# A change to a kernel

A Trainium2 kernel in raw Bass. Each change is traced through the code before it is run; then its result is given, and at the end why.

## The inputs

From the reference program:

~~~python
D_MODEL = 1024
BATCH = 1
SEQ = 256
DEPTH = 1
GRID_W = 64
MEM_LEN = 256
HG_HEADS = 8
HG_DIM = 128
HG_WIDTH = HG_HEADS * HG_DIM
HG_CHUNK = 64
NA_HEADS = 8
NA_DIM = 64
NA_WIDTH = NA_HEADS * NA_DIM
NA_KH = 8
NA_KW = 16
CA_HEADS = 4
CA_DIM = 128
CA_WIDTH = CA_HEADS * CA_DIM
N_BRANCH = 3
D_FF = 2816
CONV_W = 3
EPS = 1e-6
F_FLOOR = 1e-12
MASK_NEG = -1e30
IN_SIZES = (HG_WIDTH,) * 5 + (NA_WIDTH,) * 3 + (CA_WIDTH,) + (D_MODEL,) * N_BRANCH
IN_COLS = sum(IN_SIZES)
DEPTH_2 = 2
N_MIXERS = 2
N_RWKV_LAYERS = (DEPTH_2 + 1) // 2
N_GMLP_LAYERS = DEPTH_2 // 2
N_MEM = 256
RWKV_HEAD = 64
RWKV_HEADS = D_MODEL // RWKV_HEAD
LORA_DECAY = 64
LORA_AAA = 64
LORA_GATE = 160
GN_EPS = 64e-5
GMLP_CHUNK = 128
GMLP_WIDTH = 2 * D_MODEL
GMLP_GROUP_DIM = 128
GMLP_GROUPS = GMLP_WIDTH // GMLP_GROUP_DIM
XATTN_HEADS = 4
XATTN_HEAD_DIM = D_MODEL // XATTN_HEADS
RMS_EPS = 1e-6
_drawn_inputs = setup_inputs
def setup_inputs(seed=0):
    out = dict(first_inputs(seed))
    for name, value in second_inputs(seed + 1).items():
        if name != "x":
            out[name + "_2"] = value
    return out
def setup_inputs(seed=0):
    import zlib
    import numpy as np
    out = dict(_drawn_inputs(seed))
    spreads = {}
    factors = {'norm_mix': 3.487,
     'hg_gnorm': 4.847,
     'na_rpb': 3.557,
     'mem_norm': 8.0,
     'conv_b': 5.129,
     'mem_norm_2': 6.436,
     'xattn_norm_2': 8.0,
     'rwkv_w1_2': 4.467,
     'rwkv_w2_2': 4.595,
     'rwkv_k_k_2': 3.447,
     'rwkv_ln_b_2': 8.0,
     'gmlp_v_norm_2': 6.969,
     'ffn2_norm_2': 3.661,
     'gmlp_b_s_2': 2.883}
    for name, (base, spread) in spreads.items():
        noise = np.random.default_rng([zlib.crc32(name.encode()), seed]).standard_normal(out[name].shape)
        drawn = base * np.exp(spread * noise) if base else spread * noise
        out[name] = __import__('jax').numpy.asarray(drawn.astype(out[name].dtype))
    for name, factor in factors.items():
        out[name] = (out[name] * factor).astype(out[name].dtype)
    return out
~~~

## The kernel

This version passes the check below. Parts that the changes do not touch are left out, as marked.

~~~python
from contextlib import ExitStack
import numpy as np
import concourse.bass as bass
from concourse import mybir
F32 = mybir.dt.float32
F32R = mybir.dt.float32r
I32 = mybir.dt.int32
ALU = mybir.AluOpType
ACT = mybir.ActivationFunctionType
AX = mybir.AxisListType.X
P = 128
D = 1024
KT = D // P
T = 256
TB = T // P
FF = 2816
FIT = FF // 256
HT = FF // P
FP = KT * T
HG_H, HG_D = 8, 128
NA_H, NA_D, NA_COLS, NA_WIN = 8, 64, 64, 16
CA_H, CA_D = 4, 128
XA_H, XA_D = 4, 256
RW_H, RW_D, CH = 16, 64, 64
# ... lines 25 to 31 left out
LEVELS = (32, 16, 8, 4, 2, 1)
BANKS = 4
# ... lines 34 to 72 left out
SEG, BLK = {}, {}
_seg = _blk = 0
for _name, _banks, _blocks in SEGMENTS:
    SEG[_name], BLK[_name] = _seg, _blk
# ... lines 77 to 101 left out
class Half:
    def __init__(self, whole, part):
        self.whole, self.part = whole, part
    def __getitem__(self, at):
        rows, cols = at
        first, last = cols.start or 0, FP if cols.stop is None else cols.stop
# ... lines 108 to 126 left out
def build(nc, a):
    ctx = ExitStack()
    with ctx:
# ... lines 130 to 132 left out
        def both(name, pages=1):
            at = -(-nc.sbuf_base // 32) * 32
            plain = sb(name, [P, pages * FP])
# ... lines 136 to 150 left out
        t.page = [t.pages[:, i * FP:(i + 1) * FP] for i in range(N_PAGES)]
# ... lines 152 to 159 left out
        t.ps = ctx.enter_context(nc.psum_tensor("ps", [P, 8, 512], F32))
# ... lines 161 to 178 left out
def cst(t, name, rows=P):
# ... lines 180 to 182 left out
def par(t, name, i=0, n=1):
# ... lines 184 to 187 left out
def load_program(sp, a, t, s):
    def load(n, slot, first=False):
# ... lines 190 to 193 left out
    half = FP // 2
# ... lines 195 to 200 left out
    load(1, 1, first=True)
    sp.dma_start(t.x[:], a.x_t).then_inc(s["x_in"], 16)
    sp.dma_start(t.const[:, P:N_CONST], a.consts[:, P:N_CONST]).then_inc(s["consts_in"], 16)
    def bias(n):
        row, h = n // NA_H, n % NA_H
        part = slice(NA_COLS * (1 - row % 2), NA_COLS * (2 - row % 2))
        dst = t.page[14 + row // 2][part, :].rearrange("p (h r c) -> p h r c", h=NA_H, r=4)
# ... lines 208 to 223 left out
def tensor_program(pe, t, s):
    ps = t.ps
    def split_mm(out, w, act, start, stop, weights_move=False):
        for q, (x, y) in enumerate(((0, 0), (0, 1), (1, 0))):
            left, right = (act[y], w[x]) if weights_move else (w[x], act[y])
            mm = pe.matmul(out, left, right, start=start and q == 0, stop=stop and q == 2, skip_group_check=True)
        return mm
    def idle_products(bank, count, fresh=True):
# ... lines 232 to 240 left out
    def up_piece(n, bank, b, hf, act, name=None, at_=None):
        if hf == 0:
            bank_free(n)
        w = piece(b, hf) if at_ is None else piece(*at_)
        for kk in range(4):
            k = 4 * hf + kk
            operand_part(name, k)
            for j in range(2):
                cols = slice(kk * 256 + j * P, kk * 256 + (j + 1) * P)
                mm = split_mm(ps[:, bank, j * T:(j + 1) * T], [x[:, cols] for x in w],
                              [x[:, k * T:(k + 1) * T] for x in act],
                              start=hf == 0 and j == 0 and kk == 0, stop=k == KT - 1)
        mm.then_inc(s["piece_done"], 1)
    def token_piece(n, bank, b, hf, act, name=None):
# ... lines 255 to 279 left out
    def up_block(n, bank, b, act, name=None, between=lambda: None):
        for hf in range(2):
# ... lines 282 to 284 left out
    def wide_block(n, bank, b, name=None, between=lambda: None):
        bank_free(n + 1)
        for hf in range(2):
# ... lines 288 to 305 left out
    def token_block(n, bank, b, act, name=None):
        for hf in range(2):
            token_piece(n, bank, b, hf, act, name)
    def half_project(seg, act, first, count=2):
# ... lines 310 to 318 left out
    def project(seg, act, first=0, n=4, groups=1, token=False, name=None):
        n0, b0 = SEG[seg] + first, BLK[seg] + first
        body = token_block if token else up_block
        if groups > 1:
            with pe.Fori(0, groups) as i:
                for k in range(n):
                    body(i * n + (n0 + k), (n0 + k) % BANKS, At(i * n + (b0 + k), b0 + k), act)
            return
        for k in range(n):
            body(n0 + k, (n0 + k) % BANKS, b0 + k, act, None if k else name)
# ... lines 329 to 334 left out
        parts, bank = norm_partial(t, name), 6 if name == "mem2" else 4
# ... lines 336 to 345 left out
    def ffn(f, seg, name):
# ... lines 347 to 362 left out
        for bank in range(4, 8):
# ... lines 364 to 379 left out
        last = b + 3 * FIT - 1
# ... lines 381 to 434 left out
    def attention(head, between, ahead):
        def scores(heads):
            made = [(g, head(g)) for g in heads]
# ... lines 438 to 456 left out
        def mix(heads):
            made = [(g, head(g)) for g in heads]
            for g, a in made:
                if a.mix_ready:
                    pe.wait_ge(s["u_evac"], a.mix_ready)
# ... lines 462 to 486 left out
    half = FP // 2
# ... lines 488 to 500 left out
        a.rows = slice(0, P)
# ... lines 502 to 528 left out
        at_ = WOVEN + k // 2
# ... lines 530 to 538 left out
    def scores_free(i):
# ... lines 540 to 543 left out
        last = i - 4 if i < 16 else 2 * i - 19
        if last < 4:
            pe.wait_ge(s["hg_taken"], last + 1)
        else:
            pe.wait_ge(s["hg_kept"], last - 3)
    def step_scores(i):
        level, hh = HG_STEPS[i]
        keys, queries = hg_buf(t, i)
        if level == "same":
            pe.wait_ge(s["hg_ksum"], 1)
            pe.wait_ge(s["u_evac"], SEG["w_in"] + 12)
# ... lines 555 to 571 left out
        at_ = step_block(i)
# ... lines 573 to 612 left out
    for hf in range(2):
        w = piece(b, hf)
        for kk in range(4):
            k = 4 * hf + kk
            for bank, name, part in ((4, "rw_w", 0), (5, "rw_a", 0), (6, "rw_g", 1)):
                cols = slice(kk * 256 + part * P, kk * 256 + (part + 1) * P)
                mm = split_mm(ps[:, bank, 0:T], [x[:, cols] for x in w],
                              [x[:, k * T:(k + 1) * T] for x in mix_parts(t, name)], start=k == 0, stop=k == KT - 1)
        mm.then_inc(s["piece_done"], 1)
    w = piece(b + 1, 0)
    for k in range(KT):
        mm = split_mm(ps[:, 7, 0:T], [x[:, k * P:(k + 1) * P] for x in w],
                      [x[:, k * T:(k + 1) * T] for x in mix_parts(t, "rw_g")], start=k == 0, stop=k == KT - 1)
    mm.then_inc(s["piece_done"], 1)
    def read_block(k):
        n, b = SEG["rw_r"] + k, BLK["rw_r"] + 1 + k
        for hf in range(2):
            at_ = (BLK["rw_r"] + hf, 1 - hf) if k == 0 else (b, hf)
            up_piece(n, n % BANKS, b, hf, mix_parts(t, "rw_r"), None if k else "rw_r", at_)
# ... lines 632 to 661 left out
    project("mem2_v", mem2, n=1, token=True)
    for q in range(4):
        pe.wait_ge(s["rw_bonus_in"], q + 1)
        if q == 0:
            pe.wait_ge(s["lora_out"], 9)
        pe.matmul(ps[:, 4 + q, :], cst(t, "head_ones"), t.work[:, q * 512:(q + 1) * 512],
                  start=True, stop=True).then_inc(s["rw_bonus_sum"], 1)
    token_pair("mem2_v", mem2, 1)
    def turn_tokens(q):
# ... lines 671 to 698 stand in the diff
    rows = (slice(0, CH), slice(CH, P))
    def home(c, par):
        return rows[par if c % 2 else 1 - par]
    AR = t.pages[:, 3 * FP:11 * FP].rearrange("p (k n) -> p k n", k=2)
    def chunk_units(g):
        for u in range(4):
            for par, tok in enumerate(halves(2 * g + u // 2, u % 2)):
                for e in range(2):
                    yield u, par, tok, e
    def joint_matrices(g, left):
        bank = 4 * (g % 2) + 2
        for u, par, tok, e in chunk_units(g):
            made = ps[rows[par], bank + e, :].rearrange("p (k n) -> p k n", k=2)[:, :, u * CH:(u + 1) * CH]
# ... lines 712 to 728 stand in the diff
        pe.wait_ge(s["rw_plain"], reads_taken(g))
        joint_matrices(g, K).then_inc(s["rw_kp"], 1)
    def crossed():
        for u in range(4):
            for turn in range(2):
# ... lines 734 to 743 stand in the diff
        bank, y, inv = 4 * (g % 2) + 2, rw_product(t, g), rw_inverse(t, g)
        for u in range(4):
            for first in range(2):
                for turned in range(2):
                    for par, e in ((0, first), (1, 1 - first)):
                        across = rows[1 - par]
                        at_, x = (4 * e + u) * CH, e * 512 + 256 + u * CH
                        made, kept = y[across, at_:at_ + CH], inv[across, x:x + CH]
                        left, right = (made, kept) if turned else (kept, made)
                        mm = pe.matmul(ps[rows[par ^ turned], bank + turned, (4 * e + u) * CH:(4 * e + u + 1) * CH],
                                       left, right, start=True, stop=True)
        mm.then_inc(s["rw_z"], 1)
    def invert_last(g):
        bank, y, inv = 4 * (g % 2) + 2, rw_product(t, g), rw_inverse(t, g)
        for b in range(2):
            for e in range(2):
                for par in range(2):
                    for odd in range(2):
                        u, across = 2 * odd + b, rows[1 - par]
                        at_, x, out_ = (4 * e + u) * CH, e * 512 + 256 + u * CH, (2 * e + b) * CH
# ... lines 764 to 800 stand in the diff
    def used(b, c, e):
        at_ = b * D + scan_col(c, e)
        return slice(at_, at_ + CH)
    def rhs_at(n_, c):
        at_ = n_ * P + c % 4 // 2 * CH
        return slice(at_, at_ + CH)
    def value_part(n_, c, e, start):
        par, b = n_ % 2, n_ // 2
        return pe.matmul(ps[home(c, par), 2 * (c // 4) + e, rhs_at(n_, c)], unit(RW_M(t), c, e, b)[rows[par]],
# ... lines 810 to 828 left out
    def state_part(n_, p):
        par, b = n_ % 2, n_ // 2
        pe.wait_ge(s[f"rw_s{p}"], n_)
        for c in stream(p):
            tok = halves(c, b)[par]
            for e in range(2):
                mm = pe.matmul(ps[home(c, par), 2 * p + e, rhs_at(n_, c)], A[rows[e], tok],
# ... lines 836 to 838 left out
    def solve(n_, p):
        par, b = n_ % 2, n_ // 2
        pe.wait_ge(s[f"rw_rhs_sb{p}"], n_ + 1)
        for h in range(2):
            for e in range(2):
                for odd in range(2):
                    c = 4 * p + 2 * h + odd
                    at_, out_ = p * 256 + e * P + h * CH, 256 + (2 * e + h) * CH
                    mm = pe.matmul(ps[rows[par], 4 + 2 * p + odd, out_:out_ + CH], rw_turned(t, c, e, b)[home(c, par)],
# ... lines 848 to 851 left out
        par, b = n_ % 2, n_ // 2
# ... lines 853 to 860 left out
    def read(n_, c, e, left, right):
        key = (c // 2, e)
        at_ = c % 2 * T + n_ * CH
        mm = pe.matmul(ps[rows[e], c // 2, at_:at_ + CH], left, right, start=key not in begun, stop=False,
# ... lines 865 to 867 left out
    def read_tokens(half_, turn):
        for b in range(TB):
            for source, matrix in ((vt, RW_RK(t)), (usb, RW_RB(t))):
# ... lines 871 to 877 left out
    def read_state(n_):
        for c in range(KT):
            for e in range(2):
                mm = read(n_, c, e, rw_state(t, n_)[rows[e], c * CH:(c + 1) * CH],
                          R[rows[e], halves(c, n_ // 2)[n_ % 2]])
# ... lines 883 to 888 stand in the diff
        key_part(0, p)
    pe.wait_ge(s["rw_phase"], 1)
    value_parts(1).then_inc(s["rw_phase"], 1)
    for n_ in range(NCH):
        for p in range(2):
# ... lines 894 to 906 left out
        mm = read_state(n_)
# ... lines 908 to 923 left out
    project("rw_o", (t.page_r[10], t.page_r[7]), name="rw_o")
    def memory_heads(i):
        g0 = NA_H + CA_H + XA_H * i
        def scores(h):
            pe.wait_ge(s["u_evac"], SEG[f"xq{i}"] + h + 1)
# ... lines 929 to 934 left out
        def turn(h):
            pe.wait_ge(s["att_prob"], g0 + h + 1)
            if h >= 2:
                pe.wait_ge(s["att_turned_sb"], g0 + h - 1)
# ... lines 939 to 943 left out
        def mix(h):
            pe.wait_ge(s["att_turned_sb"], g0 + h + 1)
            if h >= 2:
                pe.wait_ge(s["att_low"], g0 + h - 1)
# ... lines 948 to 994 left out
    for first in range(0, 8, 2):
# ... lines 996 to 1036 left out
        mm = pe.matmul(ps[:, 4, 0:T], cst(t, "ones"), final_partial(t, q), start=q == 0, stop=q == 3)
# ... lines 1038 to 1040 left out
        self.number, self.first = number, first
# ... lines 1042 to 1054 left out
    page = HIDDEN_PAGES[min(f, 2)][k // 4]
    return t.page_r[page][:, k % 4 * 2 * T:(k % 4 + 1) * 2 * T]
def hidden_pair(t, f, st):
    page = HIDDEN_PAGES[min(f, 2)][st // 2]
    both = t.page_r[page][:, st % 2 * 4 * T:(st % 2 + 1) * 4 * T].rearrange("p (k a t) -> p k a t", a=2, t=T)
# ... lines 1060 to 1064 left out
def mix_parts(t, name):
    i = mix_slot(name)
    return t.page_r[10 + i], t.page_r[1 + i]
# ... lines 1068 to 1075 left out
HG_STEPS = [(level, hh) for level in ("same", 64, *LEVELS, 128) for hh in range(2)]
# ... lines 1077 to 1086 left out
def split_pair(t, first, second, m):
    base = t.pages[:, first:first + m]
    return bass.AP(tensor=base.tensor, offset=base.offset,
                   ap=[list(base.ap[0]), [2 * m, 512 // m], [second - first + m, 2], [1, m]])
def strided_pair(t, first, second):
    base = t.pages[:, first:first + 1]
    return bass.AP(tensor=base.tensor, offset=base.offset, ap=[list(base.ap[0]), [second - first, 2], [2, 512]])
# ... lines 1094 to 1113 left out
def memory_bank(i, kind, h):
    free = [(SEG[f"xo{i}"] + k) % BANKS for k in range(BANKS)]
    return {"score": (4, 5, free[0], free[1]), "turned": (6, free[2]) * 2, "out": (7, free[3]) * 2}[kind][h]
def att_turned(t, g):
    return t.page[13][:, 1024 + (g % 2) * 512:1024 + (g % 2 + 1) * 512]
def inv_at(g, lv):
    return lv * 2 + (g // 2 * 2 * (len(LEVELS) - 1) + g % 2)
# ... lines 1121 to 1124 left out
def kept_at(g, lv):
    return lv * 2 + (g // 2 * 2 * (len(LEVELS) - 2) + g % 2)
def unit(page, c, e, b):
    at = (c // 2 * 8 + e * 4 + c % 2 * 2 + b) * CH
    return page[:, at:at + CH]
def group(page, g):
    return page[:, g * 512:(g + 1) * 512]
# ... lines 1132 to 1140 stand in the diff
    return group(t.sq[:, :], g % 2)
# ... lines 1142 to 1148 stand in the diff
def rw_rhs(t):
    return t.page[9][:, 0:1024]
def rw_state(t, n):
    return t.page[11][:, (n - 1) * 512:n * 512]
def used_pairs(t, rows, b, p):
    at = b * D + p * 512
# ... lines 1155 to 1161 left out
def norm_table(t, s):
    x, h, seg = t.x[:, :], t.h[:, :], SEG
    low = Half(t.norm[:, :], 1)
    up = lambda n, f: (s["x_up"], 4 * f + 2, 2)
    rows = {
        "mem": (t.page[0], (s["mem_in"], 16, 0), ("mem_norm", 0), t.page[1]),
        "mix0": (x, (s["x_in"], 16, 0), ("norm_mix", 0), low),
        "ffn0": (x, (s["u_evac"], seg["w_out"] + 2, 2), ("norm_ffn", 0), h),
# ... lines 1170 to 1172 left out
        "x0": (x, (s["u_evac"], seg["rw_o"] + 2, 2), ("xattn_norm_2", 0), h),
        "ffn2": (x, (s["u_evac"], seg["xo0"] + 2, 2), ("ffn2_norm_2", 0), h),
        "ffn3": (x, (s["x_up"], 8 + 2, 2), ("ffn1_norm_2", 8), h),
        "mix2": (x, (s["x_up"], 12 + 2, 2), ("mix_norm_2", 8), low),
        "x1": (x, (s["u_evac"], seg["gm_o"] + 2, 2), ("xattn_norm_2", 8), h),
        "ffn4": (x, (s["u_evac"], seg["xo1"] + 2, 2), ("ffn2_norm_2", 8), h),
# ... lines 1179 to 1185 left out
def scalar_program(act, a, t, s):
    ps = t.ps
# ... lines 1188 to 1190 left out
    def high(b, halves=(0, 1)):
        b0 = block0(b) + AHEAD
        if isinstance(b, int) and b0 >= N_BLK:
            return
        b = b + AHEAD
        act.wait_ge(s["raw_in"][b0 % 2], (b0 // 2 + 1) * 16 if isinstance(b, int) else b * 8 + (16 - b0 % 2 * 8))
        for hf in halves:
            if not isinstance(b, int) or b0 >= 2:
                act.wait_ge(s["piece_done"], b * 2 + (hf - 3))
            f(t.wh[(2 * b0 + hf) % PIECE_SLOTS][:], t.raw[b0 % 2][:, hf * 1024:(hf + 1) * 1024],
              ACT.Copy).then_inc(s["high_done"], 1)
    def highs(seg, first=0, n=4):
        for k in range(n):
            high(BLK[seg] + first + k)
    def operand_high(name, src, dst, ready, width=512):
        for q in range(4):
            c = slice(q * width, (q + 1) * width)
            ready(q)
            f(dst[:, c], src[:, c], ACT.Copy).then_inc(s["op_high"], 1)
    def operand_quarter(name, src, dst, q, ready=None):
        c = slice(q * 512, (q + 1) * 512)
        act.wait_ge(s[ready or name], q + 1)
        f(dst[:, c], src[:, c], ACT.Copy).then_inc(s["op_high"], 1)
    def norm_squares(name, dst, halves=(0, 1)):
        i = NORM[name]
        src, (sem, first, step), _, _ = norms[name]
        if i:
            act.wait_ge(s["norm_part"], 2 * i)
        for hf in halves:
            act.wait_ge(sem, first + step * hf)
            c = slice(hf * 1024, (hf + 1) * 1024)
            f(dst[:, c], src[:, c], ACT.Square).then_inc(s["norm_sq"], 1)
    def log_root(dst, src, scale, col, var_read):
        f(dst, src, ACT.Ln, scale=scale, bias=t.stat[:, col:col + 1]).then_inc(s[var_read], 1)
# ... lines 1225 to 1233 left out
    def joint_root(name):
        log, inv, var, log2, std = fin_tiles(t)
# ... lines 1236 to 1238 left out
        f(log, ps[:, 4, 0:T], ACT.Ln, scale=1.0 / D, bias=eps).then_inc(s["fin_log"], 1)
        log_root(mem2_rstd(t), ps[:, 6, 0:T], 1.0 / D, COL_EPS, "norm_var")
        act.wait_ge(s["fin_log"], 1)
        f(inv, log, ACT.Exp, scale=-1.0).then_inc(s["fin_inv"], 1)
# ... lines 1243 to 1246 left out
        f(log2, var, ACT.Ln, scale=1.0 / D, bias=eps).then_inc(s["fin_log2"], 1)
# ... lines 1248 to 1255 left out
        src, (sem, first, step), gain, _ = norms[name]
# ... lines 1257 to 1271 left out
    def take(n, bank, b, dst, func=ACT.Copy):
        act.wait_ge(s["piece_done"], b * 2 + 2)
        src = ps[:, bank, :]
        if len(dst.shape) == 3:
            src = src.rearrange("p (b c) -> p b c", b=dst.shape[1])
        f(dst, src, func).then_inc(s["u_evac"], 1)
    def take_pair(n, b, page, col):
        act.wait_ge(s["piece_done"], 2 * b + 4)
        for tb in range(TB):
            f(page[:, tb * D + col:tb * D + col + 512], ps[:, (n + tb) % BANKS, :], ACT.Copy).then_inc(s["u_evac"], 1)
    def take_run(seg, page, first=0, n=4, func=ACT.Copy):
# ... lines 1283 to 1286 left out
    def take_groups(seg, page0, first, groups, func=ACT.Copy):
# ... lines 1288 to 1294 left out
    def take_tokens(seg, region, width, first=0, n=4, func=ACT.Copy):
        for k in range(n):
            high(BLK[seg] + first + k)
            dst = region.rearrange("p (b c) -> p b c", b=TB)[:, :, k * 256:(k + 1) * 256]
            take(SEG[seg] + first + k, (SEG[seg] + first + k) % BANKS, BLK[seg] + first + k, dst, func)
    def attention(scale, dst, between, ahead):
# ... lines 1301 to 1311 left out
        def turned(g):
# ... lines 1313 to 1315 left out
            to, made = (x.rearrange("p (n q) -> p n q", q=P) for x in (att_turned(t, g), ps[:, 6, :]))
            f(to, made[:, :, ::-1] if g < NA_H else made, ACT.Copy).then_inc(s["att_turned_sb"], 1)
        def out_high(g, heads):
            act.wait_ge(s["att_out"], g + heads)
            f(dst(g)[0], ps[:, 7, 0:T], ACT.Copy).then_inc(s["att_high"], heads)
# ... lines 1321 to 1340 left out
    for q in range(4):
# ... lines 1342 to 1347 left out
        if q == 1:
            act.wait_ge(s["first_in"], 16)
            f(t.wh[0][:], t.raw[0][:, 0:1024], ACT.Copy).then_inc(s["high_done"], 1)
# ... lines 1351 to 1390 left out
    for at_ in range(8):
# ... lines 1392 to 1397 left out
    for at_ in (12, 13):
# ... lines 1399 to 1407 left out
        page, k = (t.page[4], t.page[8], t.page[9], t.page[2])[at_ // 4 - 6], at_ % 4
# ... lines 1409 to 1433 left out
    def take_scores(i):
        level, hh = HG_STEPS[i]
# ... lines 1436 to 1449 left out
        else:
            for par, rows in enumerate(halves):
                dst = t.page[14][rows, hh * 1024:(hh + 1) * 1024].rearrange("p (n c) -> p n c", c=P)
# ... lines 1453 to 1457 left out
        for par, rows in enumerate(halves):
# ... lines 1459 to 1476 left out
        at_ = step_block(i)
# ... lines 1478 to 1521 left out
    def hidden_high(fi, st, k):
        act.wait_ge(s["hidden_made"], st + (fi * FIT + 1))
        f(hidden_parts(t, k)[0], t.work[:, k * 512:(k + 1) * 512], ACT.Copy).then_inc(s["hidden_high"], 1)
    def ffn(fi, seg, early, late, prev=None, end=lambda *step: None):
# ... lines 1526 to 1535 left out
        def two_steps(i, first=False):
            for k in range(2):
# ... lines 1538 to 1540 left out
                last = isinstance(i, int) and i == trips - 1
# ... lines 1542 to 1567 left out
        two_steps(0, first=True)
# ... lines 1569 to 1572 left out
    def conv_middle(st, tile, k, half):
        act.wait_ge(s["u_evac"], st * 2 + (SEG["ffn0"] + half + 1))
# ... lines 1575 to 1593 left out
    def swiglu(fi, seg, prev=None, first=3, then=None):
        n0, b = SEG[seg], BLK[seg]
        late_norm(seg, prev, range(first, 4))
        def crossed(dst, bank, b_):
            act.wait_ge(s["piece_done"], 2 * b_ + 2)
            f(dst.rearrange("p (n t) -> p n t", n=2), ps[:, bank:bank + 2, T:2 * T], ACT.Copy).then_inc(s["crossed"], 1)
        def hidden_high(st):
            act.wait_ge(s["hidden_made"], st + (fi * FIT + 1))
            f(hidden_pair(t, fi, st)[0], tiles(t.work[:, st % 2 * 512:(st % 2 + 1) * 512], 2),
              ACT.Copy).then_inc(s["hidden_high"], 1)
# ... lines 1604 to 1632 left out
    def blocks(seg, page, first, n=1):
        take_run(seg, page[:, first * 512:], first, n)
    def memory_values(first, n=2):
# ... lines 1636 to 1660 left out
    def take_read(k):
        n = SEG["rw_r"] + k
        act.wait_ge(s["piece_done"], 2 * (BLK["rw_r"] + 1 + k) + (1 if k == 0 else 2))
        f(t.page[7][:, k * 512:(k + 1) * 512], ps[:, n % BANKS, :], ACT.Copy).then_inc(s["u_evac"], 1)
# ... lines 1665 to 1683 left out
    f(t.page[3], t.page[3], ACT.Exp, scale=-RATE).then_inc(s["rw_exp"], 1)
    f(t.page[11], t.page[2], ACT.Exp, scale=RATE).then_inc(s["rw_exp"], 1)
    f(t.page[2], t.page[2], ACT.Exp, scale=-RATE).then_inc(s["rw_exp"], 1)
# ... lines 1687 to 1701 left out
    f(t.page[13][:, 0:1024].rearrange("p (a b) -> p a b", a=2), ps[:, 4:6, :], ACT.Copy)
    f(t.page[13][:, 1024:].rearrange("p (a b) -> p a b", a=2), ps[:, 6:8, :], ACT.Copy).then_inc(s["lora_out"], 1)
    mixed_high("rw_v")
    memory_values(1, 1)
    for q in range(4):
        c = slice(q * 512, (q + 1) * 512)
        act.wait_ge(s["rw_bonus_sum"], q + 1)
        f(t.page[0][:, c], ps[:, 4 + q, :], ACT.Copy).then_inc(s["rw_bonus_sb"], 1)
    highs("mem2_v", 1, 2)
    take_pair(SEG["mem2_v"] + 1, BLK["mem2_v"] + 1, t.page[15], 512)
    def take_turned(first, n):
        for q in range(first, first + n):
# ... lines 1714 to 1748 stand in the diff
            act.wait_ge(s["rw_rhs1"], n_)
        else:
            act.wait_ge(s["rw_phase"], 2)
        f(rw_rhs(t)[:, 256:512].rearrange("p (e n) -> p e n", e=2), ps[:, 2:4, n_ * P:(n_ + 1) * P],
          ACT.Copy, scale=-1.0).then_inc(s["rw_rhs_sb1"], 1)
        act.wait_ge(s["rw_u1"], n_ + 1)
        f(used_pairs(t, po, b, 1), made_pairs(t, po, 1), ACT.Copy).then_inc(s["rw_u_sb1"], 1)
# ... lines 1756 to 1771 left out
    def memory_heads(i):
        g0 = NA_H + CA_H + XA_H * i
        def exp(h):
            act.wait_ge(s["att_max"], g0 + h + 1)
# ... lines 1776 to 1780 left out
        def turned(h):
            act.wait_ge(s["att_turned"], g0 + h + 1)
            f(memory_turned(t, h), ps[:, memory_bank(i, "turned", h), :], ACT.Copy).then_inc(s["att_turned_sb"], 1)
        def out(h):
            act.wait_ge(s["att_out"], g0 + h + 1)
            f(memory_out(t, h)[0], ps[:, memory_bank(i, "out", h), :], ACT.Copy).then_inc(s["att_high"], 1)
# ... lines 1787 to 1789 left out
        turned(0)
        exp(2)
        turned(1)
        exp(3)
        out(0)
        turned(2)
        out(1)
        turned(3)
# ... lines 1798 to 1813 left out
    f(t.stat[:, 44:46], ps[:, 5, 0:TB], ACT.Ln, scale=1.0 / D, bias=t.stat[:, COL_EPS:COL_EPS + 1]).then_inc(s["gm_root"], 1)
# ... lines 1815 to 1817 left out
    def gate_gelu(k):
        c = slice(k * 512, (k + 1) * 512)
        act.wait_ge(s["u_evac"], (SEG["gm_u"] + k if k < 2 else SEG["gm_w"] + k - 2) + 1)
# ... lines 1821 to 1824 left out
    for k in range(4):
# ... lines 1826 to 1828 left out
        for b in range(TB):
            f(t.page[2 + b][:, c], ps[:, (n + b) % BANKS, :], ACT.Gelu_apprx_tanh,
              scale=t.stat[:, 44 + b:45 + b]).then_inc(s["u_evac"], 1)
        act.wait_ge(s["u_evac"], n + 2)
# ... lines 1833 to 1840 left out
    for q in range(4):
        c = slice(q * 512, (q + 1) * 512)
        f(t.page[3][:, c], t.page[3][:, c], ACT.Copy, scale=t.stat[:, 35:36]).then_inc(s["gm_vout1"], 1)
    def gated_high(q):
        page, c = q // 4, slice(q % 4 * 512, (q % 4 + 1) * 512)
        act.wait_ge(s["gm_mixed"], q + 1)
        f(t.page_r[10 + page][:, c], t.page[7 + page][:, c], ACT.Copy).then_inc(s["op_high"], 1)
    high(BLK["gm_w"])
    gate_gelu(2)
    for k, behind in enumerate(MIX_BEHIND):
# ... lines 1851 to 1864 left out
def vector_program(dve, t, s):
    ps = t.ps
    norms = norm_table(t, s)
    link = Link(dve, s["dve_chain"])
    ts, tt, stt = dve.tensor_scalar, dve.tensor_tensor, dve.scalar_tensor_tensor
    def low(b, halves=(0, 1)):
        b0 = block0(b) + AHEAD
        if isinstance(b, int) and b0 >= N_BLK:
            return
        b = b + AHEAD
        for hf in halves:
            i = (2 * b0 + hf) % PIECE_SLOTS
            dve.wait_ge(s["high_done"], b * 2 + (hf + 1))
            tt(t.wl[i][:], t.raw[b0 % 2][:, hf * 1024:(hf + 1) * 1024], t.wh[i][:].bitcast(F32),
               ALU.subtract).then_inc(s["low_done"], 1)
    def lows(seg, first=0, n=4):
        for k in range(n):
            low(BLK[seg] + first + k)
# ... lines 1883 to 1886 left out
    def operand_low(name, src, high, dst, width=512):
        for q in range(4):
            c = slice(q * width, (q + 1) * width)
            dve.wait_ge(s["op_high"], 4 * OPERAND[name] + q + 1)
            tt(dst[:, c], src[:, c], high[:, c].bitcast(F32), ALU.subtract).then_inc(s["op_low"], 1)
    def operand_quarter(name, src, high, dst, q):
        c = slice(q * 512, (q + 1) * 512)
        dve.wait_ge(s["op_high"], 4 * OPERAND[name] + q + 1)
        tt(dst[:, c], src[:, c], high[:, c].bitcast(F32), ALU.subtract).then_inc(s["op_low"], 1)
    def norm_parts(name, squares, halves=(0, 1)):
        parts = norm_partial(t, name)
        def made(ins, hf):
            if hf == 0:
                ins.then_inc(s["norm_part"], 1)
                return
            link(ins)
            tt(parts[:, 0:T], parts[:, 0:T], parts[:, T:2 * T], ALU.add).then_inc(s["norm_part"], 1)
        for hf in halves:
# ... lines 1905 to 1913 left out
    def norm_scale(name, rstd=None):
        src, _, gain, dst = norms[name]
# ... lines 1916 to 1948 left out
    def residual(seg, first=0, n=4, then=None):
        for k in range(first, first + n):
# ... lines 1951 to 1957 left out
            tt(t.x[:, c], ps[:, n_ % BANKS, :], t.x[:, c], ALU.add).then_inc(s["u_evac"], 1)
# ... lines 1959 to 1969 left out
    def attention(scale, dst, piece, behind):
        def pre(g):
            st = (g % 2) * 8
            blocks = lambda ap: ap.rearrange("p (b m) -> p b m", b=TB)
            src, drawn = blocks(ps[:, 4 + g % 2, :]), scale(g)
            dve.wait_ge(s["att_scores"], g + 1)
            if g < NA_H:
# ... lines 1977 to 1980 left out
                made, drawn = blocks(att_buf(t, g)), 1.0
# ... lines 1982 to 2088 left out
    def running_keys(d):
        dve.wait_ge(s["hg_log"], 2 * d + 2)
        dst = t.page[(7, 3)[d]]
# ... lines 2092 to 2120 left out
    def expo(i):
        level, hh = HG_STEPS[i]
        half = slice(hh * 1024, (hh + 1) * 1024)
# ... lines 2124 to 2172 left out
    def gated(m):
        seg, gate = (("na_o", 8), ("ca_o", 9))[m // 2]
        dve.wait_ge(s["att_gates"], m // 2 + 1)
        for k in (m % 2 * 2, m % 2 * 2 + 1):
# ... lines 2177 to 2179 left out
            dst = t.page[10] if seg == "na_o" else t.work
# ... lines 2181 to 2184 left out
    def decayed(i):
        half = slice(HG_STEPS[i][1] * 1024, (HG_STEPS[i][1] + 1) * 1024)
# ... lines 2187 to 2189 left out
    def keep(i):
        level, hh = HG_STEPS[i]
# ... lines 2192 to 2195 left out
        mask = folded(t, f"pair{level}").bitcast(I32)
# ... lines 2197 to 2208 left out
        at_ = step_block(i - 1)
# ... lines 2210 to 2256 left out
    def joint_norm(name):
        log, inv, var, log2, std = fin_tiles(t)
# ... lines 2259 to 2270 left out
    def ffn(fi, seg, early, step, links, prev=None, end=lambda st, k: None):
# ... lines 2272 to 2280 left out
        def two_steps(i):
            for k in range(2):
                r = b + 2 + 3 * k
                blk = [i * 6 + (r + j) if isinstance(i, int) else At(i * 6 + (r + j), r + j) for j in range(3)]
                last = isinstance(i, int) and i == trips - 1
# ... lines 2286 to 2319 left out
    def conv_scale(st, k, half):
        dve.wait_ge(s["piece_done"], 2 * BLK["ffn0"] + 2 + 2 * half if isinstance(st, int) and st == 0
                    else st * 6 + (2 * BLK["ffn0"] + 2 * half - 2 * ends(st)))
        scaled(t.page[13][:, k * 1024 + half * 512:k * 1024 + (half + 1) * 512],
               ps[:, (SEG["ffn0"] + 2 * k + half) % BANKS, :].rearrange("p (n t) -> p n t", n=2),
               2).then_inc(s["u_evac"], 1)
    def conv_taps(st, tile, k, half):
        dve.wait_ge(s["conv_mid"], st * 2 + (half + 1))
# ... lines 2328 to 2347 left out
    def swiglu(fi, seg, prev=None, then=None, after=lambda q: None):
        n0, b = SEG[seg], BLK[seg]
        late_norm(seg, prev)
        def whole(out, bank, done):
# ... lines 2352 to 2354 left out
            dve.sem_inc(s["u_evac"], 2)
        for st in range(FIT):
            k, done = st % 2, 2 * ((fi - 1) * FIT + st)
            gate = t.work[:, 1024 + k * 512:1536 + k * 512]
            made = t.page[13][:, k * 512:(k + 1) * 512]
            plain = t.work[:, k * 512:(k + 1) * 512]
# ... lines 2361 to 2374 left out
            tt(plain, made, gate, ALU.mult).then_inc(s["hidden_made"], 1)
# ... lines 2376 to 2378 left out
            tt(low_, tiles(plain, 2), high_.bitcast(F32), ALU.subtract).then_inc(s["hidden_ready"], 1)
        d = b + 2 * FIT
        def x_quarter(q):
            dve.wait_ge(s["piece_done"], 2 * d + quarter_pieces(q))
            c = slice(q * 512, (q + 1) * 512)
            made, x = ps[:, down_bank(q):down_bank(q) + 2, :], tiles(t.x[:, c], 2)
            link(stt(x, made[:, :, 0:T], 0.5, x, ALU.mult, ALU.add))
            stt(x, made[:, :, T:2 * T], 0.5, x, ALU.mult, ALU.add).then_inc(s["x_up"], 1)
# ... lines 2387 to 2413 left out
    def mixed(name):
        high_, low_ = mix_parts(t, name)
        plain = t.page[1 + mix_slot(name)]
# ... lines 2417 to 2440 left out
    dve.wait_ge(s["u_evac"], SEG["rw_k"] + 4)
# ... lines 2442 to 2455 left out
    tt(t.page[3], t.page[2], t.page[11], ALU.subtract).then_inc(s["rw_cum"], 1)
# ... lines 2457 to 2459 left out
    for half in range(2):
        for k in range(4):
            c = slice((4 * half + k) * T, (4 * half + k + 1) * T)
            ins = ts(spare[:, k * T:(k + 1) * T], t.page[12][:, c], 1.0, par(t, "rwkv_k_a_2", 4 * half + k),
                     ALU.subtract, ALU.mult)
        link(ins)
        for k in range(4):
            c = slice((4 * half + k) * T, (4 * half + k + 1) * T)
# ... lines 2468 to 2484 left out
    dve.wait_ge(s["u_evac"], SEG["rw_r"] + 4)
# ... lines 2486 to 2491 left out
    mixed("rw_v")
    lows("mem2_v", 0, 1)
    link(tt(t.page[4], t.page[4], t.page[12], ALU.mult))
    tt(t.page[4], t.page[4], t.page[11], ALU.mult)
    lows("mem2_v", 1, 1)
    tt(t.page[11], t.page[8], t.page[11], ALU.mult)
    dve.tensor_copy(t.pc[:, :].rearrange("p (a b) -> p a b", b=1),
# ... lines 2499 to 2505 stand in the diff
        return ps[:, bank:bank + 2, j * 256:(j + 1) * 256].rearrange("p e (n j) -> p e n j", j=CH)
    def mask(name):
        return folded(t, name).unsqueeze(1).unsqueeze(1).broadcast_to([P, 2, 4, CH])
    def inverse_parts(g):
        return rw_inverse(t, g).rearrange("p (e k n j) -> p e k n j", e=2, k=2, j=CH)
    def first_inverse(g):
        dve.wait_ge(s["rw_lx"], g + 1)
# ... lines 2513 to 2520 stand in the diff
        turned = inverse_parts(g)[:, :, 1]
        dve.wait_ge(s["rw_lx_read"], 2 * g + 2)
# ... lines 2523 to 2531 stand in the diff
                made_ = lambda k: ps[:, 4 * (g % 2) + 2 + k, :].rearrange("p (e n) -> p e n", e=2)
                dve.wait_ge(s["rw_z"], inv_at(g, lv) + 1)
                tt(kept, kept, made_(0), ALU.subtract).then_inc(s["rw_z_sb"], 1)
# ... lines 2535 to 2541 stand in the diff
            tt(t.page[0], t.page[0], t.page[9], ALU.mult)
    def new_state(n_, p):
        cols = slice(p * 256, (p + 1) * 256)
        blocks = lambda ap: ap.rearrange("p (c i) -> p c i", i=CH)
        out, gained = rw_state(t, n_ + 1)[:, cols], ps[:, 5 + 2 * p, 0:256]
# ... lines 2547 to 2550 left out
        tt(blocks(out), blocks(out if n_ else gained), pc, ALU.mult).then_inc(s[f"rw_s{p}"], 1)
# ... lines 2552 to 2586 left out
    def memory_heads(i, query):
        g0 = NA_H + CA_H + XA_H * i
        def top(h):
            st = memory_stat(h)
            dve.wait_ge(s["att_scores"], g0 + h + 1)
# ... lines 2592 to 2594 left out
        def probs(h):
            st, buf = memory_stat(h), memory_probs(t, h)
            dve.wait_ge(s["att_exp"], g0 + h + 1)
# ... lines 2598 to 2602 left out
        def low_out(h):
            high_, low_ = memory_out(t, h)
            dve.wait_ge(s["att_high"], g0 + h + 1)
            tt(low_, ps[:, memory_bank(i, "out", h), :], high_.bitcast(F32), ALU.subtract).then_inc(s["att_low"], 1)
# ... lines 2607 to 2618 left out
    def memory_attention(i, then, prev=None):
# ... lines 2620 to 2622 left out
        def query(k):
# ... lines 2624 to 2626 left out
            scaled(t.page[0][:, k * 512:(k + 1) * 512],
                   ps[:, (SEG[f"xq{i}"] + k) % BANKS, :].rearrange("p (n t) -> p n t", n=2),
                   2).then_inc(s["u_evac"], 1)
# ... lines 2630 to 2639 left out
    def gate_half(k):
        n, b = (SEG["gm_u"] + k, BLK["gm_u"] + k) if k < 2 else (SEG["gm_w"] + k - 2, BLK["gm_w"] + k - 2)
        dve.wait_ge(s["piece_done"], 2 * b + 2)
        scaled(t.pages[:, k * 512:(k + 1) * 512],
               ps[:, n % BANKS, :].rearrange("p (n t) -> p n t", n=2), 2).then_inc(s["u_evac"], 1)
# ... lines 2645 to 2660 left out
        page = q // 4
# ... lines 2662 to 2678 left out
    for k, behind in enumerate(MIX_BEHIND):
# ... lines 2680 to 2684 left out
    for q in range(4):
# ... lines 2686 to 2690 left out
        tt(t.x[:, c], ps[:, (SEG["gm_o"] + q) % BANKS, :], t.x[:, c], ALU.add).then_inc(s["u_evac"], 1)
# ... lines 2692 to 2700 left out
def pool_program(pool, t, s):
# ... lines 2702 to 2715 left out
    def mask(name):
        return folded(t, name).unsqueeze(1).broadcast_to([P, 8, CH])
    def masked(page, g, name, ready):
        pool.wait_ge(s["rw_plain"], ready)
        matrix = wide(group(page, g))
        pool.tensor_tensor(matrix, matrix, mask(name), ALU.mult).then_inc(s["rw_masked"], 1)
    pairs = range(0, KT // 2, 2)
    for g0 in pairs:
        for lv in range(len(LEVELS) - 1):
            for g in (g0, g0 + 1):
                if lv == 0:
                    pool.wait_ge(s["rw_lt"], g + 1)
                else:
                    pool.wait_ge(s["rw_y"], inv_at(g, lv - 1) + 1)
# ... lines 2730 to 2734 left out
    for g0 in pairs:
# ... lines 2736 to 2776 left out
def ffn_blocks(up, down, gated=True):
# ... lines 2778 to 2782 left out
    blocks = [a[0], b[0]]
# ... lines 2784 to 2787 left out
def weight_stream(i):
# ... lines 2789 to 2819 left out
    blocks = []
# ... lines 2821 to 2855 left out
~~~

## The check

Each version is built for the chip and then run in the instruction-level simulator with its race detector on. The run must end, and the outputs must be finite and agree with the reference within bounds. A version can fail by a data race, a semaphore race, a deadlock, NaN or inf, wrong values, a read of memory that it has not written, or a refusal by the build. The simulator fills memory that was never written with NaN and refuses most reads of bytes that still belong to an earlier tile.

## Change 1, to the kernel above

~~~diff
--- before.py
+++ after.py
@@ -671,28 +671,27 @@
         src = (t.page[4], t.page[11], t.page[9])[q // 4]
         b, c0 = q % 4 // 2, q % 2 * 4
         if q == 0:
-            pe.wait_ge(s["rw_dec"], 1)
-        if q == 8:
             pe.wait_ge(s["u_evac"], SEG["rw_v"] + 4)
             pe.wait_ge(s["rw_centre"], 1)
-        if q < 4:
-            pe.wait_ge(s["rw_bonus_sb"], q + 1)
-        else:
-            pe.wait_ge(s["rw_t_sb"], q - 3)
+        if q >= 2:
+            pe.wait_ge(s["rw_t_sb"], q - 1)
         for c in range(4):
-            made = ps[:, 4 + q % 4, c * P:(c + 1) * P]
+            made = ps[:, 4 + q % 2, c * P:(c + 1) * P]
             tokens = src[:, (c0 + c) * T + b * P:(c0 + c) * T + (b + 1) * P]
             if q >= 8:
                 mm = pe.matmul(made, tokens, t.centre[:], start=True, stop=True)
             else:
                 mm = pe.transpose(made, tokens, cst(t, "ident"))
         mm.then_inc(s["rw_t"], 1)
-    project("rw_v", mix_parts(t, "rw_v"), n=2, name="rw_v")
-    for q in range(8):
-        turn_tokens(q)
-    project("rw_v", mix_parts(t, "rw_v"), first=2, n=2)
-    for q in range(8, 12):
-        turn_tokens(q)
+    def value_piece(k, hf):
+        if hf == 0 and k < 2:
+            pe.wait_ge(s["rw_bonus_sb"], 4)
+        elif hf == 0:
+            pe.wait_ge(s["u_evac"], SEG["rw_v"] + k - 1)
+        up_piece(SEG["rw_v"] + k, value_bank(k), BLK["rw_v"] + k, hf, mix_parts(t, "rw_v"), None if k else "rw_v")
+    for k in range(2):
+        for hf in range(2):
+            value_piece(k, hf)
     A, B, K, R = t.page[3], t.page[4], t.page[11], t.page[7]
     def halves(c, b):
         return [slice(c * T + (2 * b + par) * CH, c * T + (2 * b + par + 1) * CH) for par in range(2)]
@@ -712,17 +711,19 @@
             mm = pe.matmul(made, left[rows[e], tok], AR[rows[e], :, tok], start=True, stop=True)
         return mm
     def lower_matrices(g):
-        if g == 1:
-            pe.wait_ge(s["rw_t_sb"], 12)
+        if g == 0:
+            pe.wait_ge(s["rw_dec"], 1)
+            pe.wait_ge(s["u_evac"], SEG["rw_v"])
         if g >= 2:
             pe.wait_ge(s["rw_zt_sb"], inv_at(g - 2, len(LEVELS) - 2) + 1)
         joint_matrices(g, B).then_inc(s["rw_lx"], 1)
     def inverse_matrices(g):
-        bank = 4 * (g % 2)
+        if g % 2:
+            pe.wait_ge(s["rw_lx_read"], 2 * g)
         for turned, (left, right) in enumerate(((A, B), (B, A))):
             for u, par, tok, e in chunk_units(g):
                 at_ = (4 * turned + u) * CH
-                mm = pe.matmul(ps[rows[par ^ turned], bank + e, at_:at_ + CH], left[rows[e], tok], right[rows[e], tok],
+                mm = pe.matmul(ps[rows[par ^ turned], e, at_:at_ + CH], left[rows[e], tok], right[rows[e], tok],
                                start=True, stop=True)
         mm.then_inc(s["rw_ab"], 1)
     def key_matrices(g):
@@ -734,10 +735,10 @@
                 for par in range(2):
                     yield u, par, par ^ turn
     def invert_y(g):
-        bank, level, inv = 4 * (g % 2), rw_level(t, g), rw_inverse(t, g)
+        level, inv = rw_level(t, g), rw_inverse(t, g)
         for u, par, e in crossed():
             at_, x = (4 * e + u) * CH, e * 512 + u * CH
-            mm = pe.matmul(ps[rows[1 - par], bank + e, u * CH:(u + 1) * CH], level[rows[par], at_:at_ + CH],
+            mm = pe.matmul(ps[rows[1 - par], g % 2, at_:at_ + CH], level[rows[par], at_:at_ + CH],
                            inv[rows[par], x:x + CH], start=True, stop=True)
         mm.then_inc(s["rw_y"], 1)
     def invert_z(g):
@@ -764,37 +765,54 @@
                         mm = pe.matmul(ps[home(odd, par), bank + odd, out_:out_ + CH], y[across, at_:at_ + CH],
                                        inv[across, x:x + CH], start=True, stop=True)
         mm.then_inc(s["rw_z"], 1)
-    def first_level(g0):
+    def first_level(g0, fill):
         for g in (g0, g0 + 1):
             key_matrices(g)
+            pe.wait_ge(s["rw_lx_read"], 2 * g0 + 4)
             pe.wait_ge(s["rw_xx"], g + 1)
             pe.wait_ge(s["rw_lm"], inv_at(g, 0) + 1)
             invert_y(g)
+        fill()
         for g in (g0, g0 + 1):
             pe.wait_ge(s["rw_xt"], g + 1)
             pe.wait_ge(s["rw_plain"], keys_taken(g))
             pe.wait_ge(s["rw_y_sb"], inv_at(g, 0) + 1)
             invert_z(g)
-    def next_level(g0, before, lv, second=invert_z):
+    def next_level(g0, before, lv, second=invert_z, fill=lambda: None):
         for g in (g0, g0 + 1):
             pe.wait_ge(s["rw_z_sb"], kept_at(g, before) + 1)
             pe.wait_ge(s["rw_lm"], inv_at(g, lv) + 1)
             pe.sem_inc(s["rw_pass"], 1)
             invert_y(g)
+        fill()
         for g in (g0, g0 + 1):
             pe.wait_ge(s["rw_zt_sb"], inv_at(g, before) + 1)
             pe.wait_ge(s["rw_y_sb"], inv_at(g, lv) + 1)
             pe.sem_inc(s["rw_pass"], 1)
             second(g)
     last = len(LEVELS) - 2
-    for g in range(0, KT // 2, 2):
-        for g_ in (g, g + 1):
-            lower_matrices(g_)
-            inverse_matrices(g_)
-        first_level(g)
-        with pe.Fori(0, last - 1) as i:
-            next_level(g, i, i + 1)
-        next_level(g, last - 1, last, invert_last)
+    def turns(*qs):
+        for q in qs:
+            turn_tokens(q)
+    def begin_pair(g0, behind):
+        lower_matrices(g0)
+        behind[0]()
+        inverse_matrices(g0)
+        behind[1]()
+        lower_matrices(g0 + 1)
+        behind[2]()
+        inverse_matrices(g0 + 1)
+        behind[3]()
+    begin_pair(0, (lambda: None, lambda: value_piece(2, 0), lambda: value_piece(2, 1), lambda: value_piece(3, 0)))
+    first_level(0, lambda: value_piece(3, 1))
+    with pe.Fori(0, last - 1) as i:
+        next_level(0, i, i + 1)
+    next_level(0, last - 1, last, invert_last)
+    begin_pair(2, (lambda: turns(0, 1), lambda: turns(2, 3), lambda: turns(4, 5), lambda: turns(6, 7)))
+    first_level(2, lambda: turns(8, 9))
+    with pe.Fori(0, last - 1) as i:
+        next_level(2, i, i + 1)
+    next_level(2, last - 1, last, invert_last, lambda: turns(10, 11))
     vt, bt, kt_, usb = t.page[1], t.page[5], t.page[6], t.page[4]
     def token_cols(b, c, e):
         return slice(b * D + c * P + e * RW_D, b * D + c * P + (e + 1) * RW_D)
@@ -883,6 +901,7 @@
         return mm
     pe.wait_ge(s["rw_masked"], KT // 2)
     pe.wait_ge(s["rw_zt_sb"], inv_at(2, last) + 1)
+    pe.wait_ge(s["rw_t_sb"], 12)
     value_parts(0).then_inc(s["rw_phase"], 1)
     pe.wait_ge(s["rw_zt_sb"], inv_at(3, last) + 1)
     for p in range(2):
@@ -1132,9 +1151,11 @@
 def RW_M(t):
     return t.page[8]
 def RW_RB(t):
-    return t.page[10]
+    return t.h
 def RW_RK(t):
     return t.page[2]
+def value_bank(k):
+    return 4 + k % 2
 def rw_lower(t, g):
     return group(t.work[:, :], g)
 def rw_level(t, g):
@@ -1142,7 +1163,7 @@
 def rw_product(t, g):
     return group(t.sq[:, :], 2 + g % 2)
 def rw_inverse(t, g):
-    return (t.page[12], t.h)[g // 2][:, g % 2 * 1024:(g % 2 + 1) * 1024]
+    return (t.page[12], t.page[10])[g // 2][:, g % 2 * 1024:(g % 2 + 1) * 1024]
 def rw_turned(t, c, e, b):
     at = e * 512 + 256 + (c % 2 * 2 + b) * CH
     return rw_inverse(t, c // 2)[:, at:at + CH]
@@ -1714,35 +1735,59 @@
             dst = (t.page[5], t.page[6], t.page[1])[q // 4]
             b, half = q % 4 // 2, q % 2
             act.wait_ge(s["rw_t"], q + 1)
-            f(dst[:, b * D + half * 512:b * D + (half + 1) * 512], ps[:, 4 + q % 4, :], ACT.Copy).then_inc(s["rw_t_sb"], 1)
-    blocks("rw_v", t.page[9], 0, 2)
-    take_turned(0, 8)
-    blocks("rw_v", t.page[9], 2)
-    high(BLK["rw_v"] + 3, (0,))
-    take(SEG["rw_v"] + 3, (SEG["rw_v"] + 3) % BANKS, BLK["rw_v"] + 3, t.page[9][:, 1536:])
-    high(BLK["rw_v"] + 3, (1,))
-    take_turned(8, 4)
+            f(dst[:, b * D + half * 512:b * D + (half + 1) * 512], ps[:, 4 + q % 2, :], ACT.Copy).then_inc(s["rw_t_sb"], 1)
+    def take_values(k):
+        take(SEG["rw_v"] + k, value_bank(k), BLK["rw_v"] + k, t.page[9][:, k * 512:(k + 1) * 512])
+    for k in range(2):
+        high(BLK["rw_v"] + k)
+        take_values(k)
     def plain(made, g, bank, col, page):
         act.wait_ge(s[made], g + 1)
         f(group(page, g).rearrange("p (e n) -> p e n", e=2), ps[:, bank:bank + 2, col:col + 256],
           ACT.Copy).then_inc(s["rw_plain"], 1)
-    for g0 in range(0, KT // 2, 2):
-        for g in (g0, g0 + 1):
-            plain("rw_lt", g, 4 * (g % 2) + 2, 256, RW_RB(t))
-        for g in (g0, g0 + 1):
-            plain("rw_kp", g, 4 * (g % 2) + 2, 0, RW_M(t))
-            plain("rw_kp", g, 4 * (g % 2) + 2, 256, RW_RK(t))
-        for lv in range(len(LEVELS) - 2):
+    def lower_plain(g):
+        plain("rw_lt", g, 4 * (g % 2) + 2, 256, RW_RB(t))
+    def key_plain(g):
+        plain("rw_kp", g, 4 * (g % 2) + 2, 0, RW_M(t))
+        plain("rw_kp", g, 4 * (g % 2) + 2, 256, RW_RK(t))
+    def take_product(g, lv):
+        act.wait_ge(s["rw_y"], inv_at(g, lv) + 1)
+        f(rw_product(t, g), ps[:, g % 2, :], ACT.Copy).then_inc(s["rw_y_sb"], 1)
+    def take_levels(g0):
+        for lv in range(1, len(LEVELS) - 2):
             for g in (g0, g0 + 1):
-                bank = 4 * (g % 2)
-                act.wait_ge(s["rw_y"], inv_at(g, lv) + 1)
-                f(rw_product(t, g).rearrange("p (e n) -> p e n", e=2), ps[:, bank:bank + 2, 0:256],
-                  ACT.Copy).then_inc(s["rw_y_sb"], 1)
+                take_product(g, lv)
+    def take_last(g0):
         for g in (g0, g0 + 1):
             bank = 4 * (g % 2) + 2
             act.wait_ge(s["rw_z"], inv_at(g, len(LEVELS) - 2) + 1)
             f(rw_inverse(t, g).rearrange("p (e k c n) -> p k c e n", e=2, k=2, c=2)[:, 1],
               ps[:, bank:bank + 2, 0:256].rearrange("p c (e n) -> p c e n", e=2), ACT.Copy).then_inc(s["rw_zt_sb"], 1)
+    lower_plain(0)
+    high(BLK["rw_v"] + 2, (0,))
+    lower_plain(1)
+    high(BLK["rw_v"] + 2, (1,))
+    take_values(2)
+    high(BLK["rw_v"] + 3, (0,))
+    for g in range(2):
+        key_plain(g)
+        take_product(g, 0)
+    high(BLK["rw_v"] + 3, (1,))
+    take_values(3)
+    take_levels(0)
+    take_last(0)
+    take_turned(0, 2)
+    lower_plain(2)
+    take_turned(2, 2)
+    lower_plain(3)
+    take_turned(4, 4)
+    for g in range(2, 4):
+        key_plain(g)
+        take_product(g, 0)
+    take_turned(8, 2)
+    take_levels(2)
+    take_turned(10, 2)
+    take_last(2)
     for n_ in range(NCH):
         b, po = n_ // 2, slice(CH * (n_ % 2), CH * (n_ % 2 + 1))
         if n_:
@@ -2499,7 +2544,7 @@
                     t.page[2].rearrange("p (a b) -> p a b", b=CH)[:, :, CH - 1:CH])
     tt(t.page[7], t.page[7], t.page[2], ALU.mult).then_inc(s["rw_dec"], 1)
     lows("mem2_v", 2, 1)
-    lows("rw_v")
+    lows("rw_v", 0, 1)
     def view(ap):
         return ap.rearrange("p (e n j) -> p e n j", e=2, j=CH)
     def made(bank, j):
@@ -2513,8 +2558,8 @@
         tt(view(rw_lower(t, g)), made(4 * (g % 2) + 2, 0), mask("strict"), ALU.mult).then_inc(s["rw_lt"], 1)
         plain, turned = (inverse_parts(g)[:, :, k] for k in range(2))
         dve.wait_ge(s["rw_ab"], g + 1)
-        tt(plain, made(4 * (g % 2), 0), mask("lower1"), ALU.mult).then_inc(s["rw_lx_read"], 1)
-        tt(turned, made(4 * (g % 2), 1), mask("upper1"), ALU.mult).then_inc(s["rw_lx_read"], 1)
+        tt(plain, made(0, 0), mask("lower1"), ALU.mult).then_inc(s["rw_lx_read"], 1)
+        tt(turned, made(0, 1), mask("upper1"), ALU.mult).then_inc(s["rw_lx_read"], 1)
         dve.wait_ge(s["rw_lx_read"], 2 * g + 1)
         tt(plain, mask("diag"), plain, ALU.subtract).then_inc(s["rw_xx"], 1)
     def first_turned(g):
@@ -2523,9 +2568,14 @@
         tt(turned, mask("diag"), turned, ALU.subtract).then_inc(s["rw_xt"], 1)
     for g0 in range(0, KT // 2, 2):
         first_inverse(g0)
+        if g0 == 0:
+            low(BLK["rw_v"] + 1)
         first_inverse(g0 + 1)
         first_turned(g0)
         first_turned(g0 + 1)
+        if g0 == 0:
+            low(BLK["rw_v"] + 2)
+        low(BLK["rw_v"] + 3, (g0 // 2,))
         for lv in range(len(LEVELS) - 2):
             for g in (g0, g0 + 1):
                 kept, turned = (rw_inverse(t, g).rearrange("p (e n) -> p e n", e=2)[:, :, c:c + 256] for c in (0, 256))
@@ -2535,7 +2585,7 @@
                 tt(turned, turned, made_(1), ALU.subtract).then_inc(s["rw_zt_sb"], 1)
         for g in (g0, g0 + 1):
             dve.wait_ge(s["rw_y"], inv_at(g, len(LEVELS) - 2) + 1)
-            tt(view(rw_product(t, g)), mask("diag"), made(4 * (g % 2), 0), ALU.subtract).then_inc(s["rw_y_sb"], 1)
+            tt(view(rw_product(t, g)), mask("diag"), view(ps[:, g % 2, :]), ALU.subtract).then_inc(s["rw_y_sb"], 1)
         if g0 == 0:
             dve.wait_ge(s["rw_bonus_sb"], 4)
             dve.wait_ge(s["u_evac"], SEG["rw_v"] + 4)
~~~

### Trace

1. Hunks in order.
- turn_tokens: q == 0 now waits on u_evac SEG["rw_v"]+4 and rw_centre; rw_dec and rw_bonus_sb waits go; banks 4 + q%2; rw_t_sb q-1. New value_piece; pieces k = 0, 1 issued.
- lower_matrices: g == 0 waits rw_dec and u_evac SEG["rw_v"]; the rw_t_sb 12 wait goes. inverse_matrices writes banks 0, 1; odd g waits rw_lx_read 2g.
- invert_y writes bank g%2, columns (4e+u)*64.
- first_level waits rw_lx_read 2*g0+4; fills carry value pieces (pair 0) and turns (pair 2).
- rw_t_sb 12 before value_parts(0).
- RW_RB becomes t.h; value_bank is 4 + k%2; the pair-2 inverse goes to page[10].
- ScalarE: takes reordered; take_product reads bank g%2.
- VectorE: low calls for rw_v spread out; reads of banks 0, 1.

2. Row tiles in invert_y. The operands sit on rows[par], the output on rows[1-par] of bank g%2. crossed yields (u, par, par^turn): (0,0,0), (0,1,1), (0,0,1), (0,1,0). Consecutive matmuls alternate row tile and quadrant pair: row tile 0 always writes partitions 64-127, row tile 64 always 0-63. The Trainium skill, "PSUM — Partial Sum Buffer", measures the collision for different row tiles into one bank and quadrant, while the vendor guide it quotes speaks of the whole bank. Before, e chose the bank: (par0,e0), (par1,e1), (par0,e1), (par1,e0), so the second and third wrote one bank from different row tiles on different quadrants back to back. The new order keeps that quadrant separation: no quadrant gets both row tiles. Each matmul has start=True and nothing accumulates, so cleared bits cost no data. Columns reach (4+3)*64+64 = 512, inside the bank. The layout (e, u, 64) matches rw_product and view().

3. Banks 0, 1 reuse. inverse_matrices(0) follows the rw_dec and u_evac SEG["rw_v"] waits, the latter covering take_pair of mem2_v. inverse_matrices(1) waits rw_lx_read 2, both reads by first_inverse(0); g = 3 waits 6. invert_y(g0) waits rw_lx_read 2*g0+4: 4 and 8, both groups' reads done. inverse_matrices(2) has no own wait; bank 0 and 1 were last read by VectorE's last-level product (rw_y_sb), which invert_last of g = 0 and 1 waited for earlier on the PE queue. In next_level, invert_y(g, lv) follows second(g) of the level before, which waited rw_y_sb inv_at(g, before)+1. These close.

4. Banks 4, 5 for values. k = 0, 1 wait rw_bonus_sb 4, all four bonus reads of banks 4-7. k = 2 waits u_evac SEG+1 (take of k = 0, bank 4), k = 3 waits SEG+2 (bank 5). turns(0) waits SEG+4; q ≥ 2 waits rw_t_sb q-1, the take of q-2 in the same bank. Banks 6, 7: lower_matrices(1) follows the rw_bonus_sb 4 wait. Bank 4 is written by value_piece(2,0), (2,1) around lower_matrices(1), which writes 6, 7; start=True there clears other banks only. Closed.

5. Deadlock check, pair 0. AHEAD and piece() are left out, so which piece a high or low feeds is not printed. With b = BLK["rw_v"], high(x) waits piece_done 2(x+AHEAD)+hf-3; load(1, 1, first=True), the two raw slots and the passing order high(b+3,0), take(b+3), high(b+3,1) bound it. In that order high(b+3,0) precedes a take needing 2(b+3)+2; for AHEAD = 2 it waits 2b+7, that is value piece (3,0) done, and hf = 1 waits 2b+8. Taking AHEAD = 2: ScalarE high(b) waits 2b+1, 2b+2; take 0; high(b+1) waits 2b+3, 2b+4; take 1; lower_plain(0); high(b+2,0) waits 2b+5 = piece (2,0). Piece (2,0) needs low(b), which is lows("rw_v",0,1), before first_inverse(0). PE: lower(0), inverse(0), piece (2,0), lower(1), piece (2,1), inverse(1), piece (3,0). Piece (3,0) needs low(b+1), issued after first_inverse(0), needing high(b+1), done early. high(b+2,1) waits 2b+6 = piece (2,1), after lower_plain(1), which needs rw_lt 2 from first_inverse(1), needing lower(1). high(b+3,0) waits piece (3,0), before first_level. VectorE low(b+2), low(b+3,0) need these highs, then go on. key_plain feeds invert_z's rw_plain wait; piece (3,1) is the fill before invert_z; high(b+3,1) waits 2b+8 after take_product. No cycle, and the placement fits AHEAD = 2 exactly.

6. key_matrices(0) waits rw_plain reads_taken(0), left out; the order of rw_plain increments (lower g0, lower g0+1, keys) is unchanged. take_product(0,0) now precedes key_plain(1): PE issues key(0), invert_y(0), key(1), invert_y(1), the same order.

7. Pair 2. PE: lower(2), t0, t1, inverse(2), t2, t3, lower(3), t4, t5, inverse(3), t6, t7. ScalarE: take_last(0), take 0, 1, lower_plain(2), take 2, 3, lower_plain(3), take 4-7. t0 needs take_values(3), earlier. t4 needs take 2, behind lower_plain(2), needing rw_lt 3, needing lower(2): done. t6 needs take 4, behind lower_plain(3), needing rw_lt 4 from first_inverse(3), which needs lower(3) and first_inverse(2) complete (rw_ab 3): both earlier. t8 waits take 6; t10 waits take 8, issued before take_levels(2). take_levels covers lv 1..3; take_turned(10,2) follows, and turns(10,11) come in the last next_level before invert_last, whose rw_y_sb is VectorE's. lower(3) waits take_last(0) of g = 1 (inv_at(1,4)+1 = 10). No cycle. low(b+3,1) on VectorE keeps low_done order: 0 then 1.

8. Buffers. page[9] values are read by turns 8-11 and by `tt(t.page[0], t.page[0], t.page[9], ALU.mult)`; rw_rhs on page[9] is written after rw_phase 2, behind rw_t_sb 12. page[10]: mix_parts gives page_r[10+i], page_r[1+i]; mix_slot is left out. The swap puts the early write (lower_plain(0), during the value pieces) in t.h and the late write (first_inverse(2)) in page[10], consistent with rw_v's operand lying in page[10]/page[1]. first_inverse(2) follows rw_lx 3 and rw_ab 3, PE increments after piece (3,1); the Trainium skill, "TensorE: Matmul & The Clock Gate", states matmuls end in program order. page[1] is written by takes 8-11, later still. RW_M page[8] is written after rw_kp 1, behind rw_dec, which follows VectorE's read of page[8]. RW_RK page[2] likewise. Pages 5, 6 are written later than before.

9. t.h written by lower_plain(0) comes earlier than the old write by first_inverse(2). Its last earlier reader is left out; the write follows rw_lt 1, behind rw_dec and the PE's earlier matmuls. rw_lower on t.work follows the bonus matmuls through rw_lx. Turns read page[4] and page[11], intact until usb and rw_state are written after the phase waits. page[12] inverse for pair 0 is written by VectorE after its own reads of page[12], with a round trip through rw_dec and rw_ab.

10. u_evac: increments for values stay on ScalarE in order; bank_free(n) waits low counts. VectorE's wait on u_evac SEG+4 after pair 0 is met by take_values(3). Fori waits keep the same inv_at counts.

11. No fault follows from the printed lines. The riskiest new access is value_piece(2,0) writing bank 4 inside the inversion, closed by `pe.wait_ge(s["u_evac"], SEG["rw_v"] + k - 1)`; next is inverse_matrices(1) reusing banks 0, 1, closed by `pe.wait_ge(s["rw_lx_read"], 2 * g)`. A residual risk is the single-bank invert_y and the earlier t.h write. The forecast is a pass.

Verdict before the run: it passes the check (chance of passing: 66 in 100).

### Result

The version passed the check. It also gave the right result on a Trainium2 chip.

## Why change 1 passed

A near version failed with a data race:

~~~text
PsumBankConflict: PSUM bank conflict (core 0): PE WRITE(ps) and the earlier DVE READ(ps) both use PSUM bank 0, partitions 64-95, and nothing orders them: the earlier instruction is DVE instruction #994 and engine PE is only synchronized with DVE instructions through #993.
Prior Instruction I-19076 : DVE TensorTensor out=[dt.float32@pages_set+25856:[[32768, 128], [512, 2], [1, 256]]] in=[dt.float32@ps_set+256:[[4096, 128], [512, 2], [1, 256]], dt.float32@const_set+1280:[[1856, 128], [0, 2], [0, 4], [1, 64]]] op=AluOpType.mult  update:S[rw_lx_read]++1
[cut]
~~~

From that version to this one:

~~~diff
--- before.py
+++ after.py
@@ -738,6 +738,6 @@
         level, inv = rw_level(t, g), rw_inverse(t, g)
         for u, par, e in crossed():
-            at_, x, out_ = (4 * e + u) * CH, e * 512 + u * CH, (4 * (g % 2) + u) * CH
-            mm = pe.matmul(ps[rows[1 - par], e, out_:out_ + CH], level[rows[par], at_:at_ + CH],
+            at_, x = (4 * e + u) * CH, e * 512 + u * CH
+            mm = pe.matmul(ps[rows[1 - par], g % 2, at_:at_ + CH], level[rows[par], at_:at_ + CH],
                            inv[rows[par], x:x + CH], start=True, stop=True)
         mm.then_inc(s["rw_y"], 1)
@@ -769,5 +769,5 @@
         for g in (g0, g0 + 1):
             key_matrices(g)
-            pe.wait_ge(s["rw_lx_read"], 2 * g0 + 3 + g % 2)
+            pe.wait_ge(s["rw_lx_read"], 2 * g0 + 4)
             pe.wait_ge(s["rw_xx"], g + 1)
             pe.wait_ge(s["rw_lm"], inv_at(g, 0) + 1)
@@ -1752,8 +1752,6 @@
         plain("rw_kp", g, 4 * (g % 2) + 2, 256, RW_RK(t))
     def take_product(g, lv):
-        at_ = g % 2 * 256
         act.wait_ge(s["rw_y"], inv_at(g, lv) + 1)
-        f(rw_product(t, g).rearrange("p (e n) -> p e n", e=2), ps[:, 0:2, at_:at_ + 256],
-          ACT.Copy).then_inc(s["rw_y_sb"], 1)
+        f(rw_product(t, g), ps[:, g % 2, :], ACT.Copy).then_inc(s["rw_y_sb"], 1)
     def take_levels(g0):
         for lv in range(1, len(LEVELS) - 2):
@@ -2588,5 +2586,5 @@
         for g in (g0, g0 + 1):
             dve.wait_ge(s["rw_y"], inv_at(g, len(LEVELS) - 2) + 1)
-            tt(view(rw_product(t, g)), mask("diag"), made(0, g % 2), ALU.subtract).then_inc(s["rw_y_sb"], 1)
+            tt(view(rw_product(t, g)), mask("diag"), view(ps[:, g % 2, :]), ALU.subtract).then_inc(s["rw_y_sb"], 1)
         if g0 == 0:
             dve.wait_ge(s["rw_bonus_sb"], 4)
~~~

Banks 0 and 1 now serve both groups of a pair. `inverse_matrices` fills them, `first_inverse(g)` reads `made(0, 0)` and then `made(0, 1)` with one `rw_lx_read` increment each, and after the second group's reads `invert_y` writes them. `pe.wait_ge(s["rw_lx_read"], 2 * g0 + 4)` holds `invert_y(g0)` until all four reads of the pair are done: 4 for pair 0, 8 for pair 2.

The near version waited for `2 * g0 + 3 + g % 2`, which is 3 for g = 0. That covers the plain read of group 1, but not its turned read. The message names that read: I-19076 reads `ps_set+256`, two banks, 256 columns, and increments `rw_lx_read`; PE was synchronized one DVE instruction short (#993 against #994). Its output offset 25856 = 12·2048 + 1024 + 256 fits the turned part of group 1 in `page[12]`. The PE write is likely the first matmul of `invert_y(0)`, at `rows[1 - par]` with par = 0, bank 0, columns 0 to 63.

The columns are disjoint, but the message judges by bank and partitions, and the Trainium skill, "PSUM — Partial Sum Buffer", states the same: two engines on one bank and quadrant collide whatever the columns. Writing bank `g % 2` alone would still hit bank 0 for g = 0 (not run), so the count of 4 is the line that closes the reported conflict. The other differing lines give each group its own bank: in the near version `invert_y(g0 + 1)` wrote banks 0 and 1, which `take_product(g0, lv)` also read, and no run shown tests that layout with the count of 4.

The trace in hindsight. Step 3 decided it: "invert_y(g0) waits rw_lx_read 2*g0+4: 4 and 8, both groups' reads done" is the wait that the near version had one short. Step 11 did not rank that line among the riskiest. Resting on left-out lines or a guess: step 3 (that `u_evac` `SEG["rw_v"]` covers `take_pair`), step 5 (`AHEAD` taken as 2), step 6 (`reads_taken`), step 8 (`mix_slot`, the VectorE side of `rw_rhs`), step 9 (the last reader of `t.h`) and step 10 (`bank_free`). The checked run found no race or deadlock at any of them. The single-bank `invert_y` with alternating row tiles on separate quadrants passed the check and gave the right result in the chip run.

To carry over. When two groups of work are moved onto the same PSUM banks, count the reader's semaphore increments up to its last read of the bank and quadrant, not of the columns about to be overwritten, and check that the next matmul waits for that full count.
